# A change to a kernel

A Trainium2 kernel in Tile. Each change is traced through the code before it is run; then its result is given, and at the end why.

## The inputs

From the reference program:

~~~python
D_MODEL = 1024
BATCH = 1
SEQ = 1024
DEPTH = 1
MIX_WIDTH = D_MODEL
MLA_WIDTH = MIX_WIDTH // 2
RET_WIDTH = MIX_WIDTH - MLA_WIDTH
MLA_HEADS = 4
MLA_NOPE_DIM = 128
MLA_ROPE_DIM = 64
MLA_QK_DIM = MLA_NOPE_DIM + MLA_ROPE_DIM
MLA_V_DIM = MLA_WIDTH // MLA_HEADS
MLA_Q_RANK = 256
MLA_KV_RANK = 128
Q_BLOCK = 128
RET_HEADS = 4
RET_HEAD_DIM = RET_WIDTH // RET_HEADS
RET_CHUNK = 128
MEM_TOKENS = 256
CROSS_HEADS = 4
CROSS_HEAD_DIM = D_MODEL // CROSS_HEADS
N_GROUPS = 4
EXPERTS_PER_GROUP = 8
N_EXPERTS = N_GROUPS * EXPERTS_PER_GROUP
TOP_K = 2
EXPERT_FF = 256
ROPE_BASE = 10000.0
EPS = 1e-6
NEG_INF = -1e30
IN_SPLITS = (MLA_Q_RANK, MLA_KV_RANK, MLA_ROPE_DIM, RET_WIDTH, RET_WIDTH, RET_WIDTH, RET_WIDTH)
IN_COLS = sum(IN_SPLITS)
kernel_name = 'hybrid_mla_retention_hmoe_block'
~~~

The reference program's inputs, by name, type and shape:

~~~text
x: float32 [1, 1024, 1024]
mem: float32 [1, 256, 1024]
positions: int32 [1, 1024]
attn_norm_g: float32 [1, 1024]
w_in: float32 [1, 1024, 2496]
mla_q_norm_g: float32 [1, 256]
mla_w_uq: float32 [1, 256, 768]
mla_kv_norm_g: float32 [1, 128]
mla_w_ukv: float32 [1, 128, 1024]
mla_q_qk_g: float32 [1, 192]
mla_k_qk_g: float32 [1, 192]
ret_gn_g: float32 [1, 512]
w_out: float32 [1, 1024, 1024]
cross_norm_g: float32 [1, 1024]
mem_norm_g: float32 [1, 1024]
cross_w_q: float32 [1, 1024, 1024]
cross_w_kv: float32 [1, 1024, 2048]
cross_q_qk_g: float32 [1, 256]
cross_k_qk_g: float32 [1, 256]
cross_w_o: float32 [1, 1024, 1024]
moe_norm_g: float32 [1, 1024]
router_w_group: float32 [1, 1024, 4]
router_b_group: float32 [1, 4]
router_w_expert: float32 [1, 1024, 32]
router_b_expert: float32 [1, 32]
expert_w_gate: float32 [1, 32, 1024, 256]
expert_w_up: float32 [1, 32, 1024, 256]
expert_w_down: float32 [1, 32, 256, 1024]
~~~

## The kernel

This version passes the check below. Parts that the changes do not touch are left out, as marked.

~~~python
import math
from contextlib import ExitStack
import numpy as np
import concourse.bass as bass
import concourse.tile as tile
from concourse import mybir
from concourse._compat import with_exitstack
import concourse._compat as _compat
def _quiet(msg, *args, **kwargs):
    pass
_compat.warn_once_per_call_stack = _quiet
_compat.log.warn_once_per_call_stack = _quiet
# ... lines 13 to 21 left out
OP = mybir.AluOpType
# ... lines 23 to 25 left out
S = 1024
D = 1024
NT = 8
# ... lines 29 to 39 stand in the diff
C1 = 6.28125
C2 = float(np.float32(int((TWO_PI - C1) * 2 ** 22) / 2 ** 22))
C3 = float(np.float32(TWO_PI - C1 - C2))
MAGIC = 1.5 * 2 ** 23
PI_IN = 3.1415925
def shape_constants():
    lg = np.log(1.0 - 2.0 ** (-5.0 - np.arange(NH)))
# ... lines 47 to 51 left out
    c["ident"] = np.eye(128, dtype=np.float32)
    j = np.arange(128)
    c["tri"] = (j[:, None] <= j[None, :]).astype(np.float32)
    c["neg"] = np.where(j[None, :] <= j[:, None], 0.0, -1e30).astype(np.float32)
    c["dec"] = np.stack([dn, up], 1).astype(np.float32).reshape(NT, 128, 2 * NH).transpose(1, 0, 2).copy()
# ... lines 57 to 67 left out
class Layer:
    def __init__(self, tc, a, out, dbg=None, stop=None):
        self.tc, self.nc, self.a, self.out, self.dbg, self.stop = tc, tc.nc, a, out, dbg or {}, stop
    def slot(self, shape, dtype=F32, name="t", bufs=2):
        return self.P.tile(shape, dtype, name=name, tag=name, bufs=bufs)
    def small(self, shape, name, dtype=F32, bufs=2):
        return self.sm.tile(shape, dtype, name=name, tag=name, bufs=bufs)
    def bank(self, role, n=512):
        t = self.ps.tile([128, 512], F32, name="ps_" + role, tag=role, bufs=self.banks[role])
        return t[:, :n]
    def psum(self, **banks):
        assert sum(banks.values()) <= 8
        self.banks = banks
        return self.tc.tile_pool(name="ps_" + "_".join(banks), bufs=1, space=PSUM, reuse_waits="tile")
# ... lines 82 to 86 left out
    def split(self, H, L, src, scale=None):
        nc = self.nc
        if scale is None:
            nc.scalar.activation(H, src, AF.Copy)
            nc.vector.tensor_tensor(L, src, H.bitcast(F32), OP.subtract)
        else:
            nc.scalar.activation(H, src, AF.Copy, scale=scale)
            nc.vector.scalar_tensor_tensor(L, src, scale, H.bitcast(F32), OP.mult, OP.subtract)
    def transposes(self, dst, src, n):
        for i in range(n):
            self.nc.tensor.transpose(dst[:, i * 128:(i + 1) * 128], src[:, i * 128:(i + 1) * 128], self.ident)
    def rsqrt(self, out, v):
        sh = list(v.shape)
        e = self.mhalf[:, :1].to_broadcast(sh) if len(sh) == 2 else self.mhalf[:, :1, None].to_broadcast(sh)
        self.nc.gpsimd.tensor_tensor(out, v, e, OP.pow)
    def wpiece(self, srcs, n, gains, name):
        raw = self.wtile().rearrange("p (k n) -> p k n", k=2)
        H = self.W.tile([128, 2, 512], F32R, name="wh", tag="wh", bufs=WB)
        L = self.W.tile([128, 2, 512], F32R, name="wl", tag="wl", bufs=WB)
        for i, s in enumerate(srcs):
            dst = raw[:, i, :n]
            if len(s.shape) == 3:
                dst = dst.rearrange("p (g c) -> p g c", g=s.shape[1])
            self.nc.sync.dma_start(dst, s)
        if gains is None:
            self.split(H[:, :len(srcs), :n], L[:, :len(srcs), :n], raw[:, :len(srcs), :n])
        else:
            for i in range(len(srcs)):
                self.split(H[:, i, :n], L[:, i, :n], raw[:, i, :n], gains[i])
        return [(H[:, i, :n], L[:, i, :n]) for i in range(len(srcs))]
    def wchunk(self, w, n, gain, nk=8):
        r = []
        for k in range(0, nk, 2):
            ks = [k, k + 1] if k + 1 < nk else [k]
            r += self.wpiece([w(i) for i in ks], n, None if gain is None else [gain[:, i:i + 1] for i in ks], "w")
        return r
    def project(self, out, xt, w):
        n = len(w)
        for k in range(n):
            self.mm3(out, xt[k][0], xt[k][1], w[k][0], w[k][1], k == 0, k == n - 1)
    def dump(self, name, ap):
        if name in self.dbg:
            self.nc.sync.dma_start(self.dbg[name], ap)
    def constants(self):
        nc, a, sm = self.nc, self.a, self.sm
        self.ident = sm.tile([128, 128], F32, name="ident", bufs=1)
        nc.sync.dma_start(self.ident, a["c_ident"])
# ... lines 134 to 136 left out
        nc.gpsimd.tensor_tensor(warm, self.mhalf, self.mhalf, OP.mult)
        nc.gpsimd.tensor_tensor(warm, warm, self.mhalf, OP.pow)
        self.gain = {}
# ... lines 140 to 146 stand in the diff
        self.negb = sm.tile([128, 128], BF, name="negb", bufs=1)
        nc.vector.tensor_copy(self.negb, negf)
        self.identb = sm.tile([128, 128], BF, name="identb", bufs=1)
        nc.vector.tensor_copy(self.identb, self.ident)
        self.dec = sm.tile([128, NT, 2, NH], F32, name="dec", bufs=1)
        nc.sync.dma_start(self.dec.rearrange("p t s h -> p t (s h)"), a["c_dec"])
        for g, n in (("mla_q_norm_g", 2), ("mla_kv_norm_g", 1), ("cross_norm_g", 8), ("mem_norm_g", 8)):
            self.load_gain(g, n)
        self.pos_tables()
    def load_gain(self, name, n):
        t = self.sm.tile([128, n], F32, name=name, bufs=1)
        self.nc.sync.dma_start(t, self.a[name][0].rearrange("(k p) -> p k", p=128))
        self.gain[name] = t
    def pos_tables(self):
        nc, a, sm = self.nc, self.a, self.sm
        pi = sm.tile([128, NT], I32, name="posi", bufs=1)
# ... lines 163 to 182 stand in the diff
            nc.vector.scalar_tensor_tensor(fl(red), fl(n), -C3, fl(red), OP.mult, OP.add)
            nc.vector.tensor_scalar(red, red, sh, PI_IN, OP.add, OP.min)
            nc.vector.tensor_scalar(red, red, -PI_IN, None, OP.max)
            nc.scalar.activation(dst, red, AF.Sin)
# ... lines 187 to 190 left out
    def mla_tables(self):
        nc, sm = self.nc, self.sm
        self.rt = {}
        gg = []
        for name in ("mla_q_qk_g", "mla_k_qk_g"):
            g = self.a[name][0]
            gb = self.small([128, 64], "gb")
            nc.sync.dma_start(gb, g[128:192].partition_broadcast(128))
            gn = self.small([128, 1], "gn")
            nc.sync.dma_start(gn, g[0:128][:, None])
            gg.append(gn)
            C = self.tab.tile([128, NT, 2, 32], F32, name="C" + name, bufs=1)
# ... lines 203 to 210 left out
    def split_T(self, src, m, name, bufs):
        H = self.slot([128, 512], F32R, name + "H", bufs)
        L = self.slot([128, 512], F32R, name + "L", bufs)
        self.split(H[:, :m * 128], L[:, :m * 128], src)
        return [(H[:, i * 128:(i + 1) * 128], L[:, i * 128:(i + 1) * 128]) for i in range(m)]
    def to_T(self, src, nblk, name, bufs, role="tr"):
        xt = []
        for b in range(0, nblk, 4):
            m = min(4, nblk - b)
            tr = self.bank(role)
            self.transposes(tr, src[:, b * 128:(b + m) * 128], m)
            xt += self.split_T(tr[:, :m * 128], m, name, bufs)
        return xt
    def to_T1(self, src, m, name, bufs, vector=False, role="tr"):
        tr = self.bank(role)
        self.transposes(tr, src, m)
        t = self.slot([128, 512], F32, name, bufs)
        if vector:
            self.nc.vector.tensor_copy(t[:, :m * 128], tr[:, :m * 128])
        else:
            self.nc.scalar.activation(t[:, :m * 128], tr[:, :m * 128], AF.Copy)
        return [t[:, i * 128:(i + 1) * 128] for i in range(m)]
    def square(self, acc, src, scale=1.0):
        n = 1
        for k in src.shape[1:]:
            n *= k
        junk = self.sm.tile([128, 512], BF, name="junk", tag="junk", bufs=1)
        j = junk[:, :n]
        self.nc.scalar.activation(j, src, AF.Square, accum_out=acc, scale=scale)
    def inv_rms(self, out, ss, n, tag):
        v = self.small(list(ss.shape), "v_" + tag)
# ... lines 242 to 248 stand in the diff
        self.ss1 = sm.tile([128, NT], F32, name="ss1", bufs=1)
        self.ssx = sm.tile([128, NT, 2], F32, name="ssx", bufs=1)
# ... lines 251 to 253 left out
        wc = None
        for tb in range(NT):
            xt = self.wtile("xin")
            nc.sync.dma_start(xt, x[tb * 128:(tb + 1) * 128, :])
            for i in range(2):
                self.square(self.ssx[:, tb, i:i + 1], xt[:, i * 512:(i + 1) * 512])
            self.xT.append(self.to_T(xt, 8, "xT", 2 * NT))
            if tb == 0:
                wc = self.wchunk(lambda k: w_in[k * 128:(k + 1) * 128, 0:448], 448, self.gain["attn_norm_g"])
            if tb in (1, 3, 7):
                t0 = {1: 0, 3: 2, 7: 4}[tb]
                nc.vector.tensor_tensor(self.ss1[:, t0:tb + 1], self.ssx[:, t0:tb + 1, 0], self.ssx[:, t0:tb + 1, 1],
                                        OP.add)
# ... lines 267 to 269 left out
        for tb in range(NT):
# ... lines 271 to 279 left out
    def phase_b(self):
        nc, a, sm = self.nc, self.a, self.sm
        w_in = a["w_in"][0]
        r2 = sm.tile([128, NT], F32, name="r2", bufs=1)
        nc.vector.tensor_tensor(r2, self.r1, self.r1, OP.mult)
        vs = sm.tile([128, NT, NH], F32, name="vs", bufs=1)
        nc.vector.tensor_tensor(vs, self.dec[:, :, 0, :], r2[:, :, None].to_broadcast([128, NT, NH]), OP.mult)
        os = sm.tile([128, NT, NH], F32, name="os", bufs=1)
        nc.vector.tensor_tensor(os, self.dec[:, :, 1, :], self.r1[:, :, None].to_broadcast([128, NT, NH]), OP.mult)
        rh = sm.tile([128, NT], F32, name="rh", bufs=1)
        nc.vector.tensor_scalar(rh, self.r1, 0.5, None, OP.mult)
        for h in range(NH):
            wc = self.wchunk(lambda k: w_in[k * 128:(k + 1) * 128, 448:2496].rearrange(
                "p (g c) -> p g c", g=4)[:, :, h * 128:(h + 1) * 128], 512, self.gain["attn_norm_g"])
            state = self.bank("st")
            mv = self.small([128, NT, 2], "mv")
            sg = [self.slot([128, 4, 128], name="sg", bufs=4) for _ in range(2)]
            mixr = [self.slot([128, 4, 128], name="mixr", bufs=4) for _ in range(2)]
            ssb = None
# ... lines 299 to 305 stand in the diff
                w2 = self.slot([128, 512], name="w2", bufs=3)
                v = w2[:, 256:384]
                nc.scalar.activation(v, p[:, 256:384], AF.Copy, scale=vs[:, tb, h:h + 1])
                y = p[:, :256].rearrange("p (q s c) -> p q s c", q=2, s=2)
                t1 = wk[:, :256].rearrange("p (q s c) -> p q s c", q=2, s=2)
                nc.vector.tensor_tensor(t1, y, self.cos[:, tb, None, None, :].to_broadcast([128, 2, 2, 64]), OP.mult)
                qk = wk[:, 256:].rearrange("p (q s c) -> p q s c", q=2, s=2)
# ... lines 313 to 315 left out
                qkf = wk[:, 256:]
                nc.vector.tensor_tensor(qkf, qkf, wk[:, :256], OP.add)
                tr = self.bank("tr")
                self.transposes(tr, qkf, 2)
                qkT = w2[:, :256]
                nc.scalar.activation(qkT, tr[:, :256], AF.Copy)
                sc = self.bank("sc")
                nc.tensor.matmul(sc[:, :128], qkT[:, 128:], qkT[:, :128], start=True, stop=True)
                sT = w2[:, 384:]
                nc.vector.tensor_tensor(sT, sc[:, :128], self.tri, OP.mult)
                o = sc[:, 128:256]
                if tb:
                    nc.tensor.matmul(o, qkT[:, :128], ssb, start=True, stop=False)
                nc.tensor.matmul(o, sT, v, start=not tb, stop=True)
# ... lines 330 to 336 stand in the diff
                bn = self.small([128, 6], "bn")
                nc.vector.bn_stats(bn, on)
                nc.vector.bn_aggr(mv[:, tb], bn)
            ve = self.small([128, NT], "ve")
            nc.vector.tensor_scalar(ve, mv[:, :, 1], EPS, None, OP.add)
            rs = self.small([128, NT], "rs")
            self.rsqrt(rs, ve)
            nc.vector.tensor_tensor(rs, rs, rh, OP.mult)
            for tb in range(NT):
                on = mixr[tb // 4][:, tb % 4]
                nc.vector.tensor_scalar(on, on, mv[:, tb, 0:1], rs[:, tb:tb + 1], OP.subtract, OP.mult)
                nc.vector.tensor_tensor(on, on, sg[tb // 4][:, tb % 4], OP.mult)
                if tb % 4 == 3:
                    rows = slice((tb - 3) * 128, (tb + 1) * 128)
                    for dst in [self.mrd] + ([self.dbg["mixr"]] if "mixr" in self.dbg else []):
                        nc.sync.dma_start(dst[rows, h * 128:(h + 1) * 128].rearrange("(t p) c -> p t c", p=128),
                                          mixr[tb // 4])
    def rope_mla(self, out, y, tb, name, heads):
        nc = self.nc
        C, Sn = self.rt[name]
# ... lines 357 to 362 left out
    def phase_c(self):
        nc, a, sm = self.nc, self.a, self.sm
# ... lines 365 to 374 left out
        V = []
        def prepare(tb):
# ... lines 377 to 396 left out
            for i in range(2):
                p = self.bank("pj", 384)
                self.project(p, cT[:2], wuq[i])
                p = p.rearrange("p (h c) -> p h c", h=2)
                for h in range(2):
                    self.square(st[:, 2 * i + h:2 * i + h + 1], p[:, h])
                q = self.slot([128, 3, 128], name="qn")
                nc.scalar.activation(q[:, :2], p[:, :, :128], AF.Copy)
                self.rope_mla(q[:, 2].rearrange("p (h s c) -> p h s c", h=2, s=2),
                              p[:, :, 128:].rearrange("p h (s c) -> p h s c", s=2), tb, "mla_q_qk_g", 2)
                tr = self.bank("trp")
                self.transposes(tr, q.rearrange("p k c -> p (k c)"), 3)
                H = self.slot([128, 3, 128], F32R, name="qTH", bufs=4)
                L = self.slot([128, 3, 128], F32R, name="qTL", bufs=4)
                self.split(H, L, tr[:, :384].rearrange("p (k c) -> p k c", k=3))
                qT.append((H, L))
            f = self.small([128, 8], "f8")
            self.inv_rms(f, st, 192, "f8")
            fq = self.small([128, 4], "fq")
# ... lines 416 to 422 stand in the diff
            nc.vector.tensor_tensor(kr, kr1.rearrange("p h s c -> p h (s c)").to_broadcast([128, NH, 64]),
                                    f[:, 4:8, None].to_broadcast([128, NH, 64]), OP.mult)
            tr = self.bank("trp")
            self.transposes(tr, kn.rearrange("p k c -> p (k c)"), 4)
            self.split(KN[0][:, :, tk], KN[1][:, :, tk], tr.rearrange("p (k c) -> p k c", k=4), self.ggn)
            tr = self.bank("trp")
# ... lines 429 to 431 left out
        def attend(tb, qT, fq):
            tk = slice(tb * 128, (tb + 1) * 128)
# ... lines 434 to 436 left out
            po = self.bank("po")
            for h in range(NH):
                i, hh = divmod(h, 2)
                qH, qL = qT[i]
                rows = slice(64 * hh, 64 * hh + 64)
                mx = self.small([128, 4], "mx")
                sc = []
                for g, (k0, k1) in enumerate(groups):
                    s = self.bank("sc")
                    sn = s[:, :k1 - k0]
                    self.mm3(sn, qH[:, hh], qL[:, hh], KN[0][:, h, k0:k1], KN[1][:, h, k0:k1], True, False)
                    self.mm3(sn, qH[rows, 2], qL[rows, 2], KR[0][rows, i, k0:k1], KR[1][rows, i, k0:k1], False,
                             g < ng - 1)
                    if g == ng - 1:
                        nc.tensor.matmul(s[:, k1 - k0 - 128:k1 - k0], self.identb, self.negb, start=False, stop=True)
                    nc.vector.tensor_reduce(mx[:, g:g + 1], sn, axis=AX.X, op=OP.max)
                    sc.append((sn, k0, k1))
                if ng == 2:
                    nc.vector.tensor_tensor(mx[:, 0:1], mx[:, 0:1], mx[:, 1:2], OP.max)
                nb = self.small([128, 1], "nb")
                nc.vector.scalar_tensor_tensor(nb, mx[:, 0:1], -1.0, fq[:, h:h + 1], OP.mult, OP.mult)
# ... lines 458 to 464 stand in the diff
                if ng == 2:
                    nc.vector.tensor_tensor(su[:, 0:1], su[:, 0:1], su[:, 1:2], OP.add)
                rc = self.small([128, 1], "rc")
                nc.vector.reciprocal(rc, su[:, 0:1])
                PT = []
# ... lines 470 to 476 stand in the diff
            oa = self.slot([128, NH, 128], name="oa")
# ... lines 478 to 522 stand in the diff
        self.inv_rms(self.rx1, t, D, "rx1")
    def phase_e0(self):
        nc, a, sm = self.nc, self.a, self.sm
        gg = []
        for name in ("cross_q_qk_g", "cross_k_qk_g"):
            g = self.small([128, 2], "g_" + name, bufs=1)
# ... lines 529 to 533 left out
        for m in range(2):
            mt = self.wtile("mem")
            nc.sync.dma_start(mt, a["mem"][0][m * 128:(m + 1) * 128, :])
            sq = self.small([128, 4], "sqm")
            for i in range(2):
                self.square(sq[:, i:i + 1], mt[:, i * 512:(i + 1) * 512])
            nc.vector.tensor_tensor(sq[:, 2:3], sq[:, 0:1], sq[:, 1:2], OP.add)
# ... lines 541 to 546 left out
        for c in range(4):
            wc = self.wchunk(lambda k: w[k * 128:(k + 1) * 128, c * 512:(c + 1) * 512], 512, self.gain["mem_norm_g"])
            for m in range(2):
                p = self.bank("pj")
                self.project(p, mT[m], wc)
                if c >= 2:
                    v = self.slot([128, 512], F32, "cVn", 4)
                    nc.scalar.activation(v, p, AF.Copy)
                    self.cV[m][c - 2] = v
                    continue
                ph = p.rearrange("p (h c) -> p h c", h=2)
                st = self.small([128, 2], "stk")
                for h in range(2):
                    self.square(st[:, h:h + 1], ph[:, h])
                f = self.small([128, 2], "fk")
                self.inv_rms(f, st, 256, "fk")
                kn = self.slot([128, 2, 256], name="ckn")
                nc.vector.tensor_tensor(kn, ph, f[:, :, None].to_broadcast([128, 2, 256]), OP.mult)
                tr = self.bank("tr")
                self.transposes(tr, kn.rearrange("p h c -> p (h c)"), 4)
                for i in range(4):
                    h, d = 2 * c + i // 2, i % 2
                    ms = slice(m * 128, (m + 1) * 128)
                    self.split(self.cK[h][0][:, d, ms], self.cK[h][1][:, d, ms], tr[:, i * 128:(i + 1) * 128],
                               ggc[:, d:d + 1])
# ... lines 572 to 583 stand in the diff
                for h in range(2):
                    self.square(st[:, h:h + 1], q[:, h * 256:(h + 1) * 256])
                f = self.small([128, 2], "fcq")
                self.inv_rms(f, st, 256, "fcq")
                nc.vector.tensor_scalar(f, f, 1.0 / 16, None, OP.mult)
                qT = self.to_T(q, 4, "qT", 2)
                s = self.bank("sc")
# ... lines 591 to 595 left out
                mx = self.small([128, 2], "cmx")
                nc.vector.tensor_reduce(mx, s.rearrange("p (h c) -> p h c", h=2), axis=AX.X, op=OP.max)
                nb = self.small([128, 2], "cnb")
                nc.vector.scalar_tensor_tensor(nb, mx, -1.0, f, OP.mult, OP.mult)
                su = self.small([128, 2], "csu")
                P = self.slot([128, 512], name="cP")
# ... lines 602 to 605 left out
                rc = self.small([128, 2], "crc")
                nc.vector.reciprocal(rc, su)
                for h in range(2):
                    hs = slice(h * 256, (h + 1) * 256)
                    nc.vector.tensor_scalar(P[:, hs], P[:, hs], rc[:, h:h + 1], None, OP.mult)
                PT = self.to_T1(P, 4, "PT", 2, True, "trb")
                po = self.bank("po")
                for i in range(4):
                    h, d = divmod(i, 2)
                    vs = slice(h * 256 + d * 128, h * 256 + d * 128 + 128)
                    for m in range(2):
                        nc.tensor.matmul(po[:, i * 128:(i + 1) * 128], self.cV[m][c][:, vs], PT[2 * h + m],
                                         start=(m == 0), stop=(m == 1))
                oc = self.slot([128, 512], name="oc")
                nc.scalar.activation(oc, po, AF.Copy)
                for dst in [self.ocd] + ([self.dbg["oc"]] if "oc" in self.dbg else []):
                    nc.sync.dma_start(dst[c * 512:(c + 1) * 512, tb * 128:(tb + 1) * 128].rearrange(
# ... lines 623 to 683 stand in the diff
        t = lambda n, name: M.tile([128, NT, n], F32, name=name, tag="g_" + name, bufs=1)
        bc = lambda ap, n: ap[:, None, :].to_broadcast([128, NT, n])
        col = lambda ap, n: ap.to_broadcast([128, NT, n])
        V = nc.vector
# ... lines 688 to 694 left out
        slot = M.tile([128, 129], F32, name="slot", bufs=1)
        nc.sync.dma_start(slot, a["c_slot"])
        lg = self.logits
        gl, el = lg[:, :, :4], lg[:, :, 4:]
        one = t(1, "one")
        def first_max(oh, z, n, pk, work):
            V.tensor_reduce(one[:, :, 0], z, axis=AX.X, op=OP.max)
# ... lines 702 to 719 left out
        V.tensor_reduce(es, w32, axis=AX.X, op=OP.add)
        V.tensor_tensor(w32, bias[:, 4:].rearrange("p (g e) -> p e g", g=4)[:, None].to_broadcast([128, NT, 8, 4]), ohb,
                        OP.mult)
        V.tensor_reduce(z, w32, axis=AX.X, op=OP.add)
# ... lines 724 to 738 left out
        for i in range(2):
            V.tensor_tensor(w8, es, oh[i], OP.mult)
            V.tensor_reduce(pw[i][:, :, 0], w8, axis=AX.X, op=OP.add)
        V.tensor_tensor(one, pw[0], pw[1], OP.add)
# ... lines 743 to 752 left out
            V.tensor_tensor(B[i][:, :, 1], B[i][:, :, 2], col(pw[i], NE), OP.mult)
        self.dump("B0", B[0].rearrange("p t s e -> p (t s e)"))
# ... lines 755 to 762 stand in the diff
        nc.tensor.matmul(pr, trib, ind.rearrange("p t e -> p (t e)"), start=True, stop=False)
        for t0 in range(NT - 1):
            nc.tensor.matmul(pr[:, (t0 + 1) * NE:], ones, ind[:, t0:t0 + 1].to_broadcast([128, NT - 1 - t0, NE]),
                             start=False, stop=(t0 == NT - 2))
        pc = self.bank("tr")
# ... lines 768 to 770 left out
        V.tensor_reduce(cnt, pc[:, :NE], axis=AX.X, op=OP.max)
        nch = M.tile([128, 1], I32, name="nch", bufs=1)
        V.tensor_scalar(cnt, cnt, float(CAP - 1), 1.0 / CAP, OP.add, OP.mult)
        V.tensor_scalar(nch, cnt, -0.5 + 0.5 / CAP, None, OP.add)
        self.nch = nch
        wr = t(NE, "wr")
        place = [M.tile([128, NT], F32, name="place%d" % i, bufs=1) for i in range(2)]
        for i in range(2):
            V.tensor_tensor(wr, pr.rearrange("p (t e) -> p t e", t=NT), B[i][:, :, 2], OP.mult)
# ... lines 780 to 787 left out
    def lists(self):
        nc, M = self.nc, self.M
        pl = self.bank("py", 3 * NE)
# ... lines 791 to 803 left out
    def overflow(self):
        tc, nc, a, M = self.tc, self.nc, self.a, self.M
        wg, wu, wd = a["expert_w_gate"][0], a["expert_w_up"][0], a["expert_w_down"][0]
        n = nc.values_load(self.nch[0:1, 0:1], min_val=1, max_val=NCHUNK)
        with tc.For_i(1, n):
# ... lines 809 to 813 left out
            with tc.For_i(0, NE) as e:
# ... lines 815 to 822 left out
                raw = [M.tile([128, 8 * FF], F32, name="raw", tag="raw", bufs=RAWB) for _ in range(3)]
# ... lines 824 to 850 left out
    def expert_act(self, p, gate):
        nc, M = self.nc, self.M
# ... lines 853 to 855 left out
        pj = lambda ap: ap.rearrange("t (p j) -> t j p", j=2)
        nc.vector.scalar_tensor_tensor(act, pj(sl), gate, pj(p[:, FF:]), OP.mult, OP.mult)
        return act.rearrange("t j p -> t (j p)")
    def moe(self):
        nc, a, M = self.nc, self.a, self.M
# ... lines 861 to 868 left out
        for e in range(NE):
# ... lines 870 to 873 left out
            raw = [M.tile([128, 8 * FF], F32, name="raw", tag="raw", bufs=RAWB) for _ in range(3)]
# ... lines 875 to 877 left out
            W = []
            for j in range(4):
                H = M.tile([128, 2, 2, FF], F32R, name="H", tag="H", bufs=HB)
                L = M.tile([128, 2, 2, FF], F32R, name="L", tag="L", bufs=HB)
# ... lines 882 to 886 left out
            for j in range(2):
                H = M.tile([128, D], F32R, name="H", tag="H", bufs=HB)
                L = M.tile([128, D], F32R, name="L", tag="L", bufs=HB)
# ... lines 890 to 892 left out
            for b in range(2):
                tr = self.bank("tr")
                self.transposes(tr, xg[:, b * 512:(b + 1) * 512], 4)
                H = M.tile([128, 512], F32R, name="xH", tag="xH", bufs=4)
                L = M.tile([128, 512], F32R, name="xL", tag="xL", bufs=4)
# ... lines 898 to 908 left out
            for i in range(2):
# ... lines 910 to 913 left out
                nc.scalar.activation(y[:, cs], py, AF.Copy)
            nc.gpsimd.indirect_dma_start(out=self.out, out_offset=bass.IndirectOffsetOnAxis(ap=self.idx[:CAP, e:e + 1],
                                                                                         axis=0),
                                         in_=y[:CAP], in_offset=None, compute_op=OP.add)
    def run(self):
        tc = self.tc
        with ExitStack() as es:
            E = es.enter_context
            self.sm = E(tc.tile_pool(name="sm", bufs=1))
            dr = E(tc.tile_pool(name="dr", bufs=1, space=DRAM))
            self.x1d = dr.tile([S, D], F32, name="x1d")
            self.hmd = dr.tile([S, D], F32, name="hmd")
            self.cd = dr.tile([S, 448], F32, name="cd")
            self.mrd = dr.tile([S, 512], F32, name="mrd")
            self.mad = dr.tile([512, S], F32, name="mad")
            self.ocd = dr.tile([D, S], F32, name="ocd")
            self.ixd = dr.tile([128, NE], I32, name="ixd")
            self.gtd = dr.tile([128, NE], F32, name="gtd")
            pool = lambda name: tc.tile_pool(name=name, bufs=1, reuse_waits="tile")
            with pool("W") as self.W:
                with pool("tab") as self.tab:
                    with pool("A") as self.P, self.psum(pj=3, tr=2, sc=2, st=1) as self.ps:
                        self.constants()
                        self.phase_a()
# ... lines 938 to 958 stand in the diff
            with pool("M") as self.M, self.psum(ab=2, py=3, tr=3) as self.ps:
                self.route()
# ... lines 961 to 965 left out
_INS = ['x', 'mem', 'positions', 'attn_norm_g', 'w_in', 'mla_q_norm_g', 'mla_w_uq', 'mla_kv_norm_g', 'mla_w_ukv',
        'mla_q_qk_g', 'mla_k_qk_g', 'ret_gn_g', 'w_out', 'cross_norm_g', 'mem_norm_g', 'cross_w_q', 'cross_w_kv',
# ... lines 968 to 985 left out
~~~

## The check

Each version is built for the chip and then run in the instruction-level simulator with its race detector on. The run must end, and the outputs must be finite and agree with the reference within bounds. A version can fail by a data race, a semaphore race, a deadlock, NaN or inf, wrong values, a read of memory that it has not written, or a refusal by the build. The simulator fills memory that was never written with NaN and refuses most reads of bytes that still belong to an earlier tile. Tile gives a tile its slot at its first write; tiles of one tag take their slots in the order in which the code first writes them, while other ready work may be reordered; a deadlock over slots is found when the kernel is built. The race detector takes semaphore waits and drains, with what follows from them, as order. Queue order serves between TensorE's matmuls and transposes, except in the row-tile case below; on another engine it does not order a compute instruction's write after an earlier compute instruction's read, whatever the distance. It also counts as data races, when nothing orders them, two engines on one PSUM bank and 32-partition quadrant, reads included; two matmuls from different row tiles of one tiling mode into one bank and quadrant; and two Pool instructions in which different Q7 cores both read or both write the same 16 partitions, the cores being counted from each operand's start partition. A wait on an engine's compute instruction covers its earlier compute instructions. Most reads of SBUF or PSUM bytes last written under another tensor's name are refused, padding included.

## Change 1, to the kernel above

~~~diff
--- before.py
+++ after.py
@@ -29,11 +29,13 @@
 EPS = 1e-6
 NE = 32
 FF = 256
-CAP = 128
+CAP = 96
 OUT_ROWS = S + 128
 NCHUNK = -(-S // CAP)
 NH = 4
-WB = 4
+WB = 7
+RB = 2
+PB = 3
 RAWB = 8
 HB = 8
 TWO_PI = 2.0 * math.pi
@@ -140,7 +142,7 @@
         self.load_gain("attn_norm_g", 8)
     def late_constants(self):
         nc, a, sm = self.nc, self.a, self.sm
-        self.tri = sm.tile([128, 128], F32, name="tri", bufs=1)
+        self.tri = self.slot([128, 128], F32, "tri", 1)
         nc.sync.dma_start(self.tri, a["c_tri"])
         negf = self.slot([128, 128], name="negf", bufs=1)
         nc.sync.dma_start(negf, a["c_neg"])
@@ -163,20 +165,20 @@
         nc.sync.dma_start(pi, a["positions"][0].rearrange("(t p) -> p t", p=128))
         pf = sm.tile([128, NT], F32, name="posf", bufs=1)
         nc.vector.tensor_copy(pf, pi)
-        fr = sm.tile([128, 64], F32, name="freq", bufs=1)
+        fr = self.slot([128, 64], F32, "freq", 1)
         nc.sync.dma_start(fr, a["c_freq"])
-        ang = self.slot([128, NT, 64], name="ang", bufs=1)
+        ang = self.slot([128, NT, 64], name="wk", bufs=3)
         for t in range(NT):
             nc.vector.tensor_scalar(ang[:, t], fr, pf[:, t:t + 1], None, OP.mult)
         self.cos = self.slot([128, NT, 64], name="cos", bufs=1)
         sn = self.slot([128, NT, 64], name="sn", bufs=1)
         for dst, sh in ((self.cos, math.pi / 2), (sn, 0.0)):
-            n = self.slot([128, NT, 64], name="n", bufs=1)
+            n = self.slot([128, NT, 64], name="wk", bufs=3)
             nc.vector.tensor_scalar(n, ang, 1.0 / TWO_PI, MAGIC + sh / TWO_PI if sh == 0.0 else 0.25, OP.mult, OP.add)
             if sh:
                 nc.vector.tensor_scalar(n, n, MAGIC, None, OP.add)
             nc.vector.tensor_scalar(n, n, MAGIC, None, OP.subtract)
-            red = self.slot([128, NT, 64], name="red", bufs=1)
+            red = self.slot([128, NT, 64], name="wk", bufs=3)
             fl = lambda x: x.rearrange("p t c -> p (t c)")
             nc.vector.scalar_tensor_tensor(fl(red), fl(n), -C1, fl(ang), OP.mult, OP.add)
             nc.vector.scalar_tensor_tensor(fl(red), fl(n), -C2, fl(red), OP.mult, OP.add)
@@ -242,7 +244,7 @@
         self.nc.vector.tensor_scalar(v, ss, 1.0 / n, EPS, OP.mult, OP.add)
         self.rsqrt(out, v)
     def wtile(self, name="raw"):
-        return self.W.tile([128, 1024], F32, name=name, tag="raw", bufs=3)
+        return self.W.tile([128, 1024], F32, name=name, tag="raw", bufs=RB)
     def phase_a(self):
         nc, a, sm = self.nc, self.a, self.sm
         x = a["x"][0]
@@ -299,7 +301,7 @@
             for tb in range(NT):
                 p = self.bank("pj")
                 self.project(p, self.xT[tb], wc)
-                tg = self.small([128, 128], "tg")
+                tg = self.slot([128, 128], name="tg")
                 nc.scalar.activation(tg, p[:, 384:512], AF.Tanh, scale=rh[:, tb:tb + 1])
                 nc.vector.scalar_tensor_tensor(sg[tb // 4][:, tb % 4], tg, 1.0, p[:, 384:512], OP.add, OP.mult)
                 wk = self.slot([128, 512], name="wk", bufs=3)
@@ -330,7 +332,7 @@
                 if tb < NT - 1:
                     nc.tensor.matmul(state[:, :128], qkf[:, 128:], v, start=(tb == 0), stop=(tb == NT - 2),
                                      skip_group_check=True)
-                    ssb = self.small([128, 128], "ssb")
+                    ssb = self.slot([128, 128], name="ssb")
                     nc.scalar.activation(ssb, state[:, :128], AF.Copy)
                 on = mixr[tb // 4][:, tb % 4]
                 nc.scalar.activation(on, o, AF.Copy, scale=os[:, tb, h:h + 1])
@@ -416,7 +418,7 @@
             nc.vector.tensor_scalar(fq, f[:, :4], 192 ** -0.5, None, OP.mult)
             for h in range(NH):
                 nc.vector.tensor_scalar(kn[:, h], kn[:, h], f[:, 4 + h:5 + h], None, OP.mult)
-            krt = self.slot([128, 512], name="krt")
+            krt = self.slot([128, 320], name="krt")
             kr1 = krt[:, 256:320].rearrange("p (h s c) -> p h s c", h=1, s=2)
             self.rope_mla(kr1, c[:, None, 384:448].rearrange("p h (s c) -> p h s c", s=2), tb, "mla_k_qk_g", 1)
             kr = krt[:, :256].rearrange("p (h c) -> p h c", h=NH)
@@ -458,7 +460,7 @@
                 su = self.small([128, 2], "su")
                 P = []
                 for g, (sn, k0, k1) in enumerate(sc):
-                    pt = self.slot([128, 512], name="P", bufs=6)
+                    pt = self.slot([128, 512], name="P", bufs=PB)
                     nc.scalar.activation(pt[:, :k1 - k0], sn, AF.Exp, bias=nb, scale=fq[:, h:h + 1],
                                          accum_out=su[:, g:g + 1])
                     P.append(pt)
@@ -470,7 +472,7 @@
                 for g, (sn, k0, k1) in enumerate(sc):
                     n = k1 - k0
                     nc.vector.tensor_scalar(P[g][:, :n], P[g][:, :n], rc, None, OP.mult)
-                    PT += self.to_T1(P[g], n // 128, "PT", 6)
+                    PT += self.to_T1(P[g], n // 128, "PT", PB)
                 for kb in range(nk):
                     nc.tensor.matmul(po[:, h * 128:(h + 1) * 128], V[kb][:, h], PT[kb], start=(kb == 0),
                                      stop=(kb == nk - 1))
@@ -478,45 +480,58 @@
             nc.scalar.activation(oa, po.rearrange("p (h c) -> p h c", h=NH), AF.Copy)
             for dst in [self.mad] + ([self.dbg["mixa"]] if "mixa" in self.dbg else []):
                 nc.sync.dma_start(dst.rearrange("(h v) t -> v h t", h=NH)[:, :, tk], oa)
+        self.sx1 = sm.tile([128, NT, 2], F32, name="sx1", bufs=1)
+        wr = self.out_weights(4)
         pre = [prepare(0)]
         for tb in range(NT):
             if tb + 1 < NT:
                 pre.append(prepare(tb + 1))
             attend(tb, *pre[tb])
-    def phase_d(self):
-        nc, a, sm = self.nc, self.a, self.sm
-        x = a["x"][0]
-        go = sm.tile([128, 8], F32, name="go", bufs=1)
-        nc.vector.memset(go[:, :4], 1.0)
-        nc.sync.dma_start(go[:, 4:8], a["ret_gn_g"][0].rearrange("(k p) -> p k", p=128))
-        self.sx1 = sm.tile([128, NT, 2], F32, name="sx1", bufs=1)
-        w = a["w_out"][0]
-        oT = [None] * NT
-        self.x1T = [[] for _ in range(NT)]
+            if tb < 4:
+                for t in (2 * tb, 2 * tb + 1):
+                    self.out_part(t, wr, self.mrd, "fl")
+            else:
+                if tb == 4:
+                    wa = self.out_weights(0)
+                for t in ((0,), (1, 2), (3, 4), (5,))[tb - 4]:
+                    self.out_part(t, wa, None, "fl")
+        self.wa = wa
+    def out_weights(self, k0):
+        nc, sm = self.nc, self.sm
+        g = None
+        if k0:
+            g = sm.tile([128, 4], F32, name="go", bufs=1)
+            nc.sync.dma_start(g, self.a["ret_gn_g"][0].rearrange("(k p) -> p k", p=128))
+        w = self.a["w_out"][0]
+        return [self.wchunk(lambda k: w[(k0 + k) * 128:(k0 + k + 1) * 128, c * 512:(c + 1) * 512], 512, g, 4)
+                for c in range(2)]
+    def out_part(self, tb, w, ret, role):
+        nc = self.nc
+        rows = slice(tb * 128, (tb + 1) * 128)
+        m = self.slot([128, 512], name="mr", bufs=2)
+        if ret is not None:
+            nc.sync.dma_start(m, ret[rows, :])
+            oT = self.to_T(m, 4, "oT", 1, role)
+        else:
+            nc.sync.dma_start(m.rearrange("v (h t) -> v h t", h=NH),
+                              self.mad.rearrange("(h v) t -> v h t", h=NH)[:, :, rows])
+            oT = self.split_T(m, 4, "oT", 1)
         for c in range(2):
             cols = slice(c * 512, (c + 1) * 512)
-            wc = self.wchunk(lambda k: w[k * 128:(k + 1) * 128, cols], 512, go)
-            for tb in range(NT):
-                rows = slice(tb * 128, (tb + 1) * 128)
-                if c == 0:
-                    ma = self.slot([128, NH, 128], name="ma")
-                    nc.sync.dma_start(ma, self.mad.rearrange("(h v) t -> v h t", h=NH)[:, :, rows])
-                    mr = self.slot([128, 512], name="mr")
-                    nc.sync.dma_start(mr, self.mrd[rows, :])
-                    oT[tb] = self.split_T(ma.rearrange("p h c -> p (h c)"), 4, "oT", 2 * NT)
-                    oT[tb] += self.to_T(mr, 4, "oT", 2 * NT)
-                xr = self.slot([128, 512], name="xr", bufs=4)
-                nc.sync.dma_start(xr, x[rows, cols])
-                p = self.bank("pj")
-                self.project(p, oT[tb], wc)
-                nc.vector.tensor_tensor(xr, p, xr, OP.add)
-                nc.sync.dma_start(self.x1d[rows, cols], xr)
+            xr = self.slot([128, 512], name="xr", bufs=2)
+            nc.sync.dma_start(xr, self.a["x"][0][rows, cols] if ret is not None else self.x1d[rows, cols])
+            p = self.bank(role)
+            self.project(p, oT, w[c])
+            nc.vector.tensor_tensor(xr, p, xr, OP.add)
+            nc.sync.dma_start(self.x1d[rows, cols], xr)
+            if ret is None:
                 self.square(self.sx1[:, tb, c:c + 1], xr)
-                P, self.P = self.P, self.X
-                self.x1T[tb] += self.to_T(xr, 4, "x1T", 2 * NT)
-                self.P = P
                 if "x1" in self.dbg:
                     nc.sync.dma_start(self.dbg["x1"][rows, cols], xr)
+    def phase_d(self):
+        nc, sm = self.nc, self.sm
+        for t in (6, 7):
+            self.out_part(t, self.wa, None, "pj")
         self.rx1 = sm.tile([128, NT], F32, name="rx1", bufs=1)
         t = self.small([128, NT], "t8")
         nc.vector.tensor_tensor(t, self.sx1[:, :, 0], self.sx1[:, :, 1], OP.add)
@@ -572,12 +587,16 @@
     def phase_e(self):
         nc, a, sm = self.nc, self.a, self.sm
         w = a["cross_w_q"][0]
-        for c in range(2):
-            wc = self.wchunk(lambda k: w[k * 128:(k + 1) * 128, c * 512:(c + 1) * 512], 512, self.gain["cross_norm_g"])
-            for tb in range(NT):
-                r = self.rx1[:, tb:tb + 1]
+        wc = [self.wchunk(lambda k: w[k * 128:(k + 1) * 128, c * 512:(c + 1) * 512], 512, self.gain["cross_norm_g"])
+              for c in range(2)]
+        for tb in range(NT):
+            x1 = self.slot([128, D], name="x1")
+            nc.sync.dma_start(x1, self.x1d[tb * 128:(tb + 1) * 128, :])
+            x1T = self.to_T(x1, 8, "x1T", 4)
+            r = self.rx1[:, tb:tb + 1]
+            for c in range(2):
                 p = self.bank("pj")
-                self.project(p, self.x1T[tb], wc)
+                self.project(p, x1T, wc[c])
                 q = self.slot([128, 512], name="cq")
                 nc.scalar.activation(q, p, AF.Copy, scale=r)
                 st = self.small([128, 2], "stq")
@@ -623,61 +642,53 @@
                         "(k p) t -> p k t", p=128), oc.rearrange("p (k t) -> p k t", k=4))
     def phase_f(self):
         nc, a, sm = self.nc, self.a, self.sm
-        gb = self.wtile("gmoe")
+        gb = self.slot([128, D], F32, "gmoe", 1)
         nc.sync.dma_start(gb, a["moe_norm_g"][0].partition_broadcast(128))
-        wr = sm.tile([128, 8, 36], F32, name="wr", bufs=1)
+        wr = self.slot([128, 8, 36], F32, "wr", 1)
         nc.sync.dma_start(wr[:, :, :4], a["router_w_group"][0].rearrange("(p k) n -> p k n", k=8))
         nc.sync.dma_start(wr[:, :, 4:], a["router_w_expert"][0].rearrange("(p k) n -> p k n", k=8))
         self.logits = sm.tile([128, NT, 36], F32, name="logits", bufs=1)
         w = a["cross_w_o"][0]
-        oT = [None] * NT
-        x2 = [None] * NT
+        wc = [self.wchunk(lambda k: w[k * 128:(k + 1) * 128, c * 512:(c + 1) * 512], 512, None) for c in range(2)]
         s2 = sm.tile([128, NT, 3], F32, name="s2", bufs=1)
         r2 = sm.tile([128, NT], F32, name="rx2", bufs=1)
-        for c in range(2):
-            cols = slice(c * 512, (c + 1) * 512)
-            wc = self.wchunk(lambda k: w[k * 128:(k + 1) * 128, cols], 512, None)
-            for tb in range(NT):
-                rows = slice(tb * 128, (tb + 1) * 128)
-                if c == 0:
-                    oT[tb] = []
-                    for i in range(2):
-                        oc = self.slot([128, 4, 128], name="ocl", bufs=4)
-                        nc.sync.dma_start(oc, self.ocd[i * 512:(i + 1) * 512, rows].rearrange("(k p) t -> p k t", p=128))
-                        oT[tb] += self.split_T(oc.rearrange("p k t -> p (k t)"), 4, "oT", 2 * NT)
-                if c == 0:
-                    x2[tb] = self.slot([128, D], F32, "x2", 10)
-                xr = x2[tb][:, cols]
-                nc.sync.dma_start(xr, self.x1d[rows, cols])
+        for tb in range(NT):
+            rows = slice(tb * 128, (tb + 1) * 128)
+            oT = []
+            for i in range(2):
+                oc = self.slot([128, 4, 128], name="ocl", bufs=4)
+                nc.sync.dma_start(oc, self.ocd[i * 512:(i + 1) * 512, rows].rearrange("(k p) t -> p k t", p=128))
+                oT += self.split_T(oc.rearrange("p k t -> p (k t)"), 4, "oT", 4)
+            x2 = self.slot([128, D], F32, "x2", 3)
+            nc.sync.dma_start(x2, self.x1d[rows, :])
+            for c in range(2):
+                cols = slice(c * 512, (c + 1) * 512)
                 p = self.bank("pj")
-                self.project(p, oT[tb], wc)
-                nc.vector.tensor_tensor(xr, p, xr, OP.add)
-                self.square(s2[:, tb, c:c + 1], xr)
-                if c == 0:
-                    continue
-                nc.sync.dma_start(self.out[rows, :], x2[tb])
-                if "x2" in self.dbg:
-                    nc.sync.dma_start(self.dbg["x2"][rows, :], x2[tb])
-                nc.vector.tensor_tensor(s2[:, tb, 2:3], s2[:, tb, 0:1], s2[:, tb, 1:2], OP.add)
-                self.inv_rms(r2[:, tb:tb + 1], s2[:, tb, 2:3], D, "rx2")
-                hm = self.slot([128, 8, 128], F32, "hm", 3)
-                for i in range(2):
-                    ks = slice(4 * i, 4 * i + 4)
-                    nc.vector.scalar_tensor_tensor(hm[:, ks], x2[tb].rearrange("t (p k) -> t k p", k=8)[:, ks],
-                                                   r2[:, tb:tb + 1], gb.rearrange("t (p k) -> t k p", k=8)[:, ks],
-                                                   OP.mult, OP.mult)
-                hmf = hm.rearrange("t k p -> t (k p)")
-                nc.sync.dma_start(self.hmd[rows, :], hmf)
-                pl = self.bank("pl")
-                for i in range(2):
-                    tr = self.bank("tr")
-                    self.transposes(tr, hmf[:, i * 512:(i + 1) * 512], 4)
-                    hT = self.slot([128, 512], F32, "hT", 4)
-                    nc.scalar.activation(hT, tr, AF.Copy)
-                    for k in range(4):
-                        nc.tensor.matmul(pl[:, :36], hT[:, k * 128:(k + 1) * 128], wr[:, 4 * i + k], start=(i + k == 0),
-                                         stop=(i + k == 4))
-                nc.vector.tensor_copy(self.logits[:, tb], pl[:, :36])
+                self.project(p, oT, wc[c])
+                nc.vector.tensor_tensor(x2[:, cols], p, x2[:, cols], OP.add)
+                self.square(s2[:, tb, c:c + 1], x2[:, cols])
+            nc.sync.dma_start(self.out[rows, :], x2)
+            if "x2" in self.dbg:
+                nc.sync.dma_start(self.dbg["x2"][rows, :], x2)
+            nc.vector.tensor_tensor(s2[:, tb, 2:3], s2[:, tb, 0:1], s2[:, tb, 1:2], OP.add)
+            self.inv_rms(r2[:, tb:tb + 1], s2[:, tb, 2:3], D, "rx2")
+            hm = self.slot([128, 8, 128], F32, "hm", 2)
+            for i in range(2):
+                ks = slice(4 * i, 4 * i + 4)
+                nc.vector.scalar_tensor_tensor(hm[:, ks], x2.rearrange("t (p k) -> t k p", k=8)[:, ks],
+                                               r2[:, tb:tb + 1], gb.rearrange("t (p k) -> t k p", k=8)[:, ks],
+                                               OP.mult, OP.mult)
+            hmf = hm.rearrange("t k p -> t (k p)")
+            nc.sync.dma_start(self.hmd[rows, :], hmf)
+            pl = self.bank("pl")
+            for i in range(2):
+                hT = self.to_T1(hmf[:, i * 512:(i + 1) * 512], 4, "hT", 3)
+                for k in range(4):
+                    nc.tensor.matmul(pl[:36, :128], wr[:, 4 * i + k], hT[k], start=(i + k == 0), stop=(i + k == 4))
+            lT = self.slot([36, 128], F32, "lT", 2)
+            nc.scalar.activation(lT, pl[:36, :128], AF.Copy)
+            nc.tensor.transpose(pl[:, 256:292], lT, self.ident[:36, :36])
+            nc.vector.tensor_copy(self.logits[:, tb], pl[:, 256:292])
         self.dump("logits", self.logits.rearrange("p t n -> p (t n)"))
     def route(self):
         nc, a, M = self.nc, self.a, self.M
@@ -755,8 +766,10 @@
         self.dump("B1", B[1].rearrange("p t s e -> p (t s e)"))
         ind = M.tile([128, NT, NE], BF, name="ind", bufs=1)
         V.tensor_tensor(ind, B[0][:, :, 2], B[1][:, :, 2], OP.add)
+        tri = M.tile([128, 128], F32, name="tri", bufs=1)
+        nc.sync.dma_start(tri, a["c_tri"])
         trib = M.tile([128, 128], BF, name="trib", bufs=1)
-        V.tensor_tensor(trib, self.tri, self.ident, OP.subtract)
+        V.tensor_tensor(trib, tri, self.ident, OP.subtract)
         ones = M.tile([128, 128], BF, name="ones", bufs=1)
         V.memset(ones, 1.0)
         pr = self.bank("ab", NT * NE)
@@ -938,21 +951,20 @@
                         self.phase_b()
                     if self.stop == "b":
                         return
-                    with pool("C") as self.P, self.psum(pj=1, trp=1, sc=3, tr=2, po=1) as self.ps:
+                    with pool("C") as self.P, self.psum(pj=2, trp=1, sc=2, tr=1, po=1, fl=1) as self.ps:
                         self.phase_c()
                 if self.stop == "c":
                     return
-                with pool("X") as self.X:
-                    with pool("D") as self.P, self.psum(pj=4, tr=4) as self.ps:
-                        self.phase_d()
-                    if self.stop == "d":
-                        return
-                    with pool("E") as self.P, self.psum(pj=2, tr=2, sc=2, trb=1, po=1) as self.ps:
-                        self.phase_e0()
-                        self.phase_e()
+                with pool("D") as self.P, self.psum(pj=4, tr=4) as self.ps:
+                    self.phase_d()
+                if self.stop == "d":
+                    return
+                with pool("E") as self.P, self.psum(pj=2, tr=2, sc=2, trb=1, po=1) as self.ps:
+                    self.phase_e0()
+                    self.phase_e()
                 if self.stop == "e":
                     return
-                with pool("F") as self.P, self.psum(pj=4, tr=3, pl=1) as self.ps:
+                with pool("F") as self.P, self.psum(pj=3, tr=3, pl=2) as self.ps:
                     self.phase_f()
                 if self.stop == "f":
                     return
~~~

### Trace

1. The hunks in order.
- Constants: `CAP` 128→96, `WB` 4→7, new `RB = 2`, `PB = 3`.
- `tri` and `freq` move to the phase pool. `ang`, `n`, `red` share tag `wk`, bufs 3.
- `wtile`: tag `raw` goes from 3 to `RB` slots.
- `tg`, `ssb` move from `sm` to `self.P`; `krt` shrinks to 320 columns.
- `P` and `PT` go from 6 slots to 3.
- Phase C gains `out_weights` and `out_part` with PSUM role `fl`; phase D keeps blocks 6 and 7.
- Phase E: both column halves of `cross_w_q` are built before one loop over `tb`; `x1` is reloaded from `x1d`.
- Phase F: same shape for `cross_w_o`; `gmoe` and `wr` move to `self.P`; logits are computed transposed into `pl[:36, :128]`, then transposed back.
- `route` loads its own `tri`. Banks are redistributed and pool X is gone.

2. `CAP`. `cnt` becomes (cnt+95)/96, then -0.5+0.5/96 is added. cnt=96 gives 1.4948, nearest 1; cnt=97 gives 1.5052, nearest 2. `NCHUNK` = 11, and 11*96 = 1056 covers 1024. The scatter uses `self.idx[:CAP]` and `y[:CAP]`, consistently. The gather and list lines are left out.

3. `wk` with three slots in `pos_tables`. `ang` lives through both trips; trip 1 adds `n` and `red`, making three live tiles. Trip 2's `n` takes the slot of trip 1's `n`, last read by the `-C3` line. Its `red` takes trip 1's `red` after the Sin. Neither earlier tile is read later, so three slots suffice.

4. `tri`. Phase B reads `self.tri` while pool A is open. The later reader, `trib`, now takes the local `tri`, written by its own DMA from `c_tri` under that name. Nothing printed reads the old tile after pool A closes.

5. `krt`. Its readers are `krt[:, 256:320]` and `krt[:, :256]`, ending exactly at 320. The transpose lines after it are left out.

6. `P` and `PT` at three. Per head, `ng` is at most 2 because `mx[:, 1:2]` is the highest partial folded in, so at most two `P` and two `PT` tiles are live. The third belongs to the next head, and the earlier ones release after their own head's transposes and matmuls. No cycle there.

7. PSUM totals. C: 2+1+2+1+1+1 = 8. D: 8. E: 2+2+2+1+1 = 8. F: 3+3+2 = 8. In `out_part`, `to_T` takes `fl`, is drained by `split`, and only then does the projection take `fl`; the single bank passes along in order.

8. Phase C weights. `out_weights(4)` calls `wchunk(..., nk=4)` twice. Each call has k = 0, 2, giving two pieces, hence four `wh` tiles and four `wl` tiles. They are live through tb = 3. The phase's own pieces (`wuq` and others) are created in left-out lines. If they number three, 3+4 = 7 fills `WB` exactly. `wa` needs four more at tb = 4, and `wr` has had its last read in `out_part(7, ...)` at tb = 3, so four slots come free. The count of the hidden pieces cannot be settled here.

9. Block indices in phase C. At tb = 4, t = 0; tb = 5 gives 1, 2; tb = 6 gives 3, 4; tb = 7 gives 5. Each `mad` column block t was written by `attend(t)` earlier. `x1d` rows are written by the `mrd` half for all eight blocks during tb = 0..3 and reread afterwards through tracked tiles. Phase D does 6 and 7, so each `sx1` column pair is written before `rx1`.

10. Phase E weights. `wc = [self.wchunk(..., 512, self.gain["cross_norm_g"]) for c in range(2)]` uses default `nk=8`. `for k in range(0, nk, 2)` makes four `wpiece` calls per c, and each does `H = self.W.tile([128, 2, 512], ..., tag="wh", bufs=WB)` and the same for `wl`. Two values of c make eight tiles per tag against seven slots. Are all eight live together? The loop does `self.project(p, x1T, wc[c])` for c = 0 and 1 in every trip from tb = 0 to 7, so each tile's last reader is in trip 7. Tile 8, the k = 6, 7 piece of c = 1, therefore needs one of tiles 1 to 7 to finish, at best one from c = 0 after trip 7.

11. Could reordering run all c = 0 projections first and free tile 1? `p = self.bank("pj")` has two slots, first written in code order. tb0/c0 completes and frees its bank. tb0/c1 can start with k = 0..5 but cannot end without tile 8, so it holds a bank. tb1/c0 uses the other bank and releases it; tb1/c1 then takes it and likewise sticks. tb2/c0 has no bank. Trips 2 to 7 of c = 0 cannot happen, so tile 1 is never released and tile 8 is never written. `x1T` confirms it: four slots hold two trips of two tiles, and those trips' tiles are still read by c = 1. The cycle is closed on every schedule.

12. Do other slots relieve it? The tiles of tags `wh`/`wl` are allocated only from `self.W`, whose bufs is `WB = 7`, and earlier phases' tiles only reduce what is free. `raw` at two is not the obstacle, since each piece's raw is released after its split.

13. Phase F repeats the pattern: `wc = [self.wchunk(..., 512, None) for c in range(2)]` makes eight tiles, all read in every trip. With three `pj` banks, tb0/c1, tb1/c1 and tb2/c1 would hold all three.

14. The remaining phase F access: `pl[:36, :128]` accumulates over eight matmuls of `wr[:, 4*i+k]` and `hT[k]`, ScalarE copies 36 rows to `lT`, and the transpose with `ident[:36, :36]` writes columns 256 to 291. The transpose reads `lT`, so it follows the ScalarE read of that bank, and the VectorE copy follows the transpose. Shapes and order hold.

15. Space. The W pool becomes 7*2*4 KiB + 2*4 KiB = 64 KiB, up from 44 KiB. `xT` in A is 64 KiB, and the printed A slots add a few tens of KiB. The full total cannot be formed, but nothing printed approaches the roughly 208 KiB that the Trainium skill's SBUF page gives as usable.

16. Weighing. The eight-against-seven demand in phase E is certain and needs no timing. It is a slot cycle that should be met while the kernel is built, before any value is computed. The hidden weight count in phase C could only bring the same kind of failure sooner. The forecast is a deadlock over slots of `wh`/`wl`.

Verdict before the run: it deadlocks (chance of passing: 3 in 100).

### Result

The version deadlocked.

~~~text
DeadlockException: Deadlock detected!
Tile x1_6795 (needed by I-6796, InstDMACopy from kernel.py::594) is waiting for a slot of tag 'x1' (without tag= or offset=, a tile's tag is its name) of pool 'E' (bufs=2); all of that tag's slots are held by x1_6395, x1_6595.
Tile wh_6187 (needed by I-6191, InstActivation from kernel.py::95) is waiting for a slot of tag 'wh' (without tag= or offset=, a tile's tag is its name) of pool 'W' (bufs=7); all of that tag's slots are held by wh_6124, wh_6133, wh_6142, wh_6151, wh_6160, wh_6169, wh_6178.
Tile raw_7816 (needed by I-7819, InstDMACopy from kernel.py::112) is waiting for a slot of tag 'raw' (without tag= or offset=, a tile's tag is its name) of pool 'W' (bufs=2); all of that tag's slots are held by raw_6186, raw_7809.
If the tiles on a line above must be live at the same time, raise bufs= for their tag or give some of them another tag.
  line 994, in kernel: with tile.TileContext(nc) as tc:
~~~

## Trying a fix

Steps 10 and 11 found it: wh_6187 is the eighth piece of phase E, against seven held from wh_6124 to wh_6178; x1_6795 is the third trip's tile. raw_6186 is that piece's raw. Step 13 names phase F's same demand. Both phases need an eighth slot.

~~~diff
--- before.py
+++ after.py
@@ -104,6 +104,7 @@
     def wpiece(self, srcs, n, gains, name):
         raw = self.wtile().rearrange("p (k n) -> p k n", k=2)
-        H = self.W.tile([128, 2, 512], F32R, name="wh", tag="wh", bufs=WB)
-        L = self.W.tile([128, 2, 512], F32R, name="wl", tag="wl", bufs=WB)
+        pool, bufs = (self.P, 1) if name == "spare" else (self.W, WB)
+        H = pool.tile([128, 2, 512], F32R, name="wh", tag="wh", bufs=bufs)
+        L = pool.tile([128, 2, 512], F32R, name="wl", tag="wl", bufs=bufs)
         for i, s in enumerate(srcs):
             dst = raw[:, i, :n]
@@ -117,9 +118,10 @@
                 self.split(H[:, i, :n], L[:, i, :n], raw[:, i, :n], gains[i])
         return [(H[:, i, :n], L[:, i, :n]) for i in range(len(srcs))]
-    def wchunk(self, w, n, gain, nk=8):
+    def wchunk(self, w, n, gain, nk=8, spare=False):
         r = []
         for k in range(0, nk, 2):
             ks = [k, k + 1] if k + 1 < nk else [k]
-            r += self.wpiece([w(i) for i in ks], n, None if gain is None else [gain[:, i:i + 1] for i in ks], "w")
+            r += self.wpiece([w(i) for i in ks], n, None if gain is None else [gain[:, i:i + 1] for i in ks],
+                             "spare" if spare and k + 2 >= nk else "w")
         return r
     def project(self, out, xt, w):
@@ -588,6 +590,6 @@
         nc, a, sm = self.nc, self.a, self.sm
         w = a["cross_w_q"][0]
-        wc = [self.wchunk(lambda k: w[k * 128:(k + 1) * 128, c * 512:(c + 1) * 512], 512, self.gain["cross_norm_g"])
-              for c in range(2)]
+        wc = [self.wchunk(lambda k: w[k * 128:(k + 1) * 128, c * 512:(c + 1) * 512], 512, self.gain["cross_norm_g"],
+                          spare=c == 1) for c in range(2)]
         for tb in range(NT):
             x1 = self.slot([128, D], name="x1")
@@ -650,5 +652,6 @@
         self.logits = sm.tile([128, NT, 36], F32, name="logits", bufs=1)
         w = a["cross_w_o"][0]
-        wc = [self.wchunk(lambda k: w[k * 128:(k + 1) * 128, c * 512:(c + 1) * 512], 512, None) for c in range(2)]
+        wc = [self.wchunk(lambda k: w[k * 128:(k + 1) * 128, c * 512:(c + 1) * 512], 512, None, spare=c == 1)
+              for c in range(2)]
         s2 = sm.tile([128, NT, 3], F32, name="s2", bufs=1)
         r2 = sm.tile([128, NT], F32, name="rx2", bufs=1)
~~~

Phases E and F each place seven pieces in pool W and the eighth in their own pool, so every piece can be written. That costs 8 KiB in E and F only; `WB = 8` would cost it in phase C too, where space is likely tight. The printed slots of E and F leave room for it. The remaining risk is a fault that the deadlock hid: left-out uses of `CAP`, or a race. Chance of passing: 77 in 100.

The patched version passed the check.

The run confirms that an eighth slot outside pool W lets phases E and F build, and nothing else failed; it was not run on a chip. The patch cures the fault and keeps the change, for 8 KiB in each of the two phases. The phrase "x1_6795 is the third trip's tile" is false: by the spacing of 200 it is likely the fourth, trip 3's. The tightness of phase C, a guess resting on left-out lines, was not tested.

## Why change 1 failed

Tiles that are live together need as many slots as their number; the code and the message give this rule. Before the change each `c` built one four-piece set and ran all `tb` before the next set, which fits `WB = 4`. Running every trip's c = 0 projection first would have freed a slot, but trips cannot run that far ahead: the four slots of `x1T` in phase E, and of `oT` in phase F, hold two trips, and c = 1 still has to read them.

On a chip. The build stops while the instructions are being ordered, so no program exists and nothing reaches a chip.

The trace in hindsight. Step 10 decided it, and its count of eight against seven is right. Step 11 is false in "tb1/c0 uses the other bank and releases it; tb1/c1 then takes it". The two `tr` banks are first written in code order, and the `qT` transposes of trip 0, c = 1, come before trip 1's `x1` transposes, so trip 1 likely never projects; x1_6395 being held fits that. "tb2/c0 has no bank" then fails with it: one `pj` bank is likely free, and what trip 2 lacks is its transposes. Step 13 is false in "tb2/c1 would hold all three". `oT` has four slots at two per trip, so tb2 can load but cannot project, and two banks are held. Phase F's eight-piece demand is real; the patched version still builds eight there, the eighth in pool F. Step 8 left the hidden weight pieces of phase C open; the patched version passes with seven slots there.

To carry over. When a loop over weight halves is turned inside out so that both halves stay live, count the pieces of all halves per tag, with the `nk` that each call takes, against `bufs`, in every phase that shares the pool. Trace first-write order through every shared tag before saying which trips still run.
